# Start-up of the first normalization (gain broadcast, scaling and splitting of the first x tiles) and the placement of small PE steps in late units

A Trainium2 kernel in raw Bass, reviewed for correctness before it was run.

## The reference

~~~python
import math, functools
import jax, jax.numpy as jnp
from jax import lax
import numpy as np
D_MODEL = 1024
BATCH = 1
SEQ = 512
DEPTH = 1
DEC_BATCH = 8
DEC_SEQ = 4
PAST_LEN = 1024
PAGE_SIZE = 128
D_A = D_MODEL // 2
G_A = 4
C_G = D_A // G_A
CHUNK = 128
HEAD_DIM = 64
H_G = 8
GROUPS = ((128, 1), (512, 4), (2048, 16))
N_GROUPS = 3
N_HEADS_B = H_G * N_GROUPS
D_QKV = N_HEADS_B * HEAD_DIM
D_B_OUT = H_G * HEAD_DIM
N_KEYS = 129
SUB_BLOCK = 128
ROT_DIM = HEAD_DIM // 4
ROPE_THETA = 500000.0
D_FF = 4 * D_MODEL
D_PLE = 256
D_IN = 2 * D_A + 3 * D_QKV + 2 * D_MODEL
EPS = 1e-6
NEG = -1e30
kernel_name = "gated_gmlp_dilated_attn_decoder_step"
def _rmsnorm(x, g):
    xf = x.astype(jnp.float32)
    y = xf * lax.rsqrt(jnp.mean(xf * xf, axis=-1, keepdims=True) + EPS) * g.astype(jnp.float32)
    return y.astype(x.dtype)
def _rotary(x, pos):
    half = ROT_DIM // 2
    inv = ROPE_THETA ** (-jnp.arange(half, dtype=jnp.float32) * 2.0 / ROT_DIM)
    ang = pos.astype(jnp.float32)[:, None] * inv[None, :]
    cos = jnp.cos(ang)[:, None, :]
    sin = jnp.sin(ang)[:, None, :]
    x1 = x[..., :half].astype(jnp.float32)
    x2 = x[..., half:ROT_DIM].astype(jnp.float32)
    rot = jnp.concatenate([x1 * cos - x2 * sin, x2 * cos + x1 * sin], axis=-1).astype(x.dtype)
    return jnp.concatenate([rot, x[..., ROT_DIM:]], axis=-1)
def _chunk_mix_prompt(u, v, w_s, b_s):
    B, S, _ = u.shape
    ws = jnp.tril(w_s.astype(jnp.float32))
    vc = v.astype(jnp.float32).reshape(B, S // CHUNK, CHUNK, G_A, C_G)
    mix = jnp.einsum('gts,bcsgd->bctgd', ws, vc) + b_s.astype(jnp.float32).T[None, None, :, :, None]
    return (u.astype(jnp.float32) * mix.reshape(B, S, D_A)).astype(u.dtype)
def _chunk_mix_sample(u, v, w_s, b_s):
    B, T, _ = u.shape
    ws = jnp.tril(w_s.astype(jnp.float32))[:, :T, :T]
    vc = v.astype(jnp.float32).reshape(B, T, G_A, C_G)
    mix = jnp.einsum('gts,bsgd->btgd', ws, vc) + b_s.astype(jnp.float32)[:, :T].T[None, :, :, None]
    return (u.astype(jnp.float32) * mix.reshape(B, T, D_A)).astype(u.dtype)
def _dilated_group_prompt(q, k, v, d):
    B, S, H, Dh = q.shape
    span = SUB_BLOCK * d
    L = -(-S // span) * span
    nb = L // span
    def to_blocks(t):
        t = jnp.pad(t.astype(jnp.float32), ((0, 0), (0, L - S), (0, 0), (0, 0)))
        t = t.reshape(B, L // d, d, H, Dh).transpose(0, 2, 1, 3, 4)
        return t.reshape(B, d, nb, SUB_BLOCK, H, Dh)
    def with_prev(t):
        prev = jnp.pad(t[:, :, :-1], ((0, 0), (0, 0), (1, 0), (0, 0), (0, 0), (0, 0)))
        return jnp.concatenate([prev, t], axis=3)
    qb = to_blocks(q)
    kk = with_prev(to_blocks(k))
    vv = with_prev(to_blocks(v))
    s = jnp.einsum('brnqhd,brnkhd->brnhqk', qb, kk) / math.sqrt(Dh)
    i = jnp.arange(SUB_BLOCK)[:, None]
    j = jnp.arange(2 * SUB_BLOCK)[None, :]
    rel = SUB_BLOCK + i - j
    band = (rel >= 0) & (rel <= N_KEYS - 1)
    exists = (jnp.arange(nb)[:, None, None] > 0) | (j >= SUB_BLOCK)[None]
    mask = (band[None] & exists)[None, None, :, None]
    s = jnp.where(mask, s, NEG)
    m = jnp.max(s, axis=-1, keepdims=True)
    e = jnp.exp(s - m)
    den = jnp.sum(e, axis=-1, keepdims=True)
    o = jnp.einsum('brnhqk,brnkhd->brnhqd', e, vv) / den
    lse = (m + jnp.log(den))[..., 0]
    o = o.transpose(0, 1, 2, 4, 3, 5).reshape(B, d, L // d, H, Dh)
    o = o.transpose(0, 2, 1, 3, 4).reshape(B, L, H, Dh)[:, :S]
    lse = lse.transpose(0, 1, 2, 4, 3).reshape(B, d, L // d, H)
    lse = lse.transpose(0, 2, 1, 3).reshape(B, L, H)[:, :S]
    return o, lse
def _dilated_group_sample(q, k, v, kv_buf, d):
    T = q.shape[1]
    Wb = kv_buf.shape[2]
    kk = jnp.concatenate([kv_buf[:, 0], k.astype(kv_buf.dtype)], axis=1)
    vv = jnp.concatenate([kv_buf[:, 1], v.astype(kv_buf.dtype)], axis=1)
    idx = Wb + jnp.arange(T)[:, None] - jnp.arange(N_KEYS)[None, :] * d
    valid = idx >= 0
    idx = jnp.maximum(idx, 0)
    kg = kk[:, idx].astype(jnp.float32)
    vg = vv[:, idx].astype(jnp.float32)
    s = jnp.einsum('bthd,btjhd->bhtj', q.astype(jnp.float32), kg) / math.sqrt(q.shape[-1])
    s = jnp.where(valid[None, None], s, NEG)
    m = jnp.max(s, axis=-1, keepdims=True)
    e = jnp.exp(s - m)
    den = jnp.sum(e, axis=-1, keepdims=True)
    o = jnp.einsum('bhtj,btjhd->bhtd', e, vg) / den
    lse = (m + jnp.log(den))[..., 0]
    new_buf = jnp.stack([kk[:, -Wb:], vv[:, -Wb:]], axis=1)
    return o.transpose(0, 2, 1, 3), lse.transpose(0, 2, 1), new_buf
def _combine(outs, lses, dtype):
    w = jax.nn.softmax(jnp.stack(lses, axis=0), axis=0)[..., None]
    o = jnp.sum(w * jnp.stack(outs, axis=0), axis=0)
    return o.reshape(*o.shape[:-2], D_B_OUT).astype(dtype)
def _dilated_prompt(q, k, v):
    S = q.shape[1]
    outs, lses, states = [], [], []
    for gi, (win, dil) in enumerate(GROUPS):
        sl = slice(gi * H_G, (gi + 1) * H_G)
        o, lse = _dilated_group_prompt(q[:, :, sl], k[:, :, sl], v[:, :, sl], dil)
        outs.append(o)
        lses.append(lse)
        wb = min(win, S)
        states.append(jnp.stack([k[:, S - wb:, sl], v[:, S - wb:, sl]], axis=1))
    return _combine(outs, lses, q.dtype), states
def _dilated_sample(q, k, v, bufs):
    outs, lses, states = [], [], []
    for gi, (win, dil) in enumerate(GROUPS):
        sl = slice(gi * H_G, (gi + 1) * H_G)
        o, lse, nb = _dilated_group_sample(q[:, :, sl], k[:, :, sl], v[:, :, sl], bufs[gi], dil)
        outs.append(o)
        lses.append(lse)
        states.append(nb)
    return _combine(outs, lses, q.dtype), states
def _layer(x, pe, pos, g_mix, w_in, g_v, w_s, b_s, g_q, g_k, w_oa, w_ob, w_o,
           g_ffn, w_ff1, w_ff2, g_ple, w_ple_gate, w_ple_proj, mix_a, mix_b):
    lead = x.shape[:-1]
    h = _rmsnorm(x, g_mix)
    z = h @ w_in
    cuts = [D_A, 2 * D_A, 2 * D_A + D_QKV, 2 * D_A + 2 * D_QKV, 2 * D_A + 3 * D_QKV,
            2 * D_A + 3 * D_QKV + D_MODEL]
    u, va, q, k, v, gate_a, gate_b = jnp.split(z, cuts, axis=-1)
    u = jax.nn.gelu(u)
    va = _rmsnorm(jax.nn.gelu(va), g_v)
    a = mix_a(u, va, w_s, b_s)
    q = _rotary(_rmsnorm(q.reshape(*lead, N_HEADS_B, HEAD_DIM), g_q), pos)
    k = _rotary(_rmsnorm(k.reshape(*lead, N_HEADS_B, HEAD_DIM), g_k), pos)
    v = v.reshape(*lead, N_HEADS_B, HEAD_DIM)
    b, kv_states = mix_b(q, k, v)
    merged = jax.nn.sigmoid(gate_a) * (a @ w_oa) + jax.nn.sigmoid(gate_b) * (b @ w_ob)
    x = x + merged @ w_o
    h2 = _rmsnorm(x, g_ffn)
    x = x + jnp.square(jax.nn.relu(h2 @ w_ff1)) @ w_ff2
    gate = jax.nn.sigmoid(_rmsnorm(x, g_ple) @ w_ple_gate)
    x = x + gate * (pe @ w_ple_proj)
    return x, kv_states, va
def setup_inputs(seed: int = 0) -> dict:
    key = jax.random.key(seed)
    ks = jax.random.split(key, 32)
    f32 = jnp.float32
    def nrm(k, shape, scale=1.0):
        return jax.random.normal(k, shape, f32) * scale
    def gain(k, shape):
        return 1.0 + 0.05 * jax.random.normal(k, shape, f32)
    out = {
        "x_prompt": nrm(ks[0], (BATCH, SEQ, D_MODEL)),
        "x_sample": nrm(ks[1], (DEC_BATCH, DEC_SEQ, D_MODEL)),
        "p_prompt": nrm(ks[2], (DEPTH, BATCH, SEQ, D_PLE)),
        "p_sample": nrm(ks[3], (DEPTH, DEC_BATCH, DEC_SEQ, D_PLE)),
        "cache_kv_w128": nrm(ks[4], (DEPTH, DEC_BATCH, 2, min(GROUPS[0][0], PAST_LEN), H_G, HEAD_DIM)),
        "cache_kv_w512": nrm(ks[5], (DEPTH, DEC_BATCH, 2, min(GROUPS[1][0], PAST_LEN), H_G, HEAD_DIM)),
        "cache_kv_w2048": nrm(ks[6], (DEPTH, DEC_BATCH, 2, min(GROUPS[2][0], PAST_LEN), H_G, HEAD_DIM)),
        "g_mix": gain(ks[7], (DEPTH, D_MODEL)),
        "w_in": nrm(ks[8], (DEPTH, D_MODEL, D_IN), D_MODEL ** -0.5),
        "g_v": gain(ks[9], (DEPTH, D_A)),
        "w_s": nrm(ks[10], (DEPTH, G_A, CHUNK, CHUNK), CHUNK ** -0.5),
        "b_s": 1.0 + 0.1 * nrm(ks[11], (DEPTH, G_A, CHUNK)),
        "g_q": gain(ks[12], (DEPTH, HEAD_DIM)),
        "g_k": gain(ks[13], (DEPTH, HEAD_DIM)),
        "w_oa": nrm(ks[14], (DEPTH, D_A, D_MODEL), D_A ** -0.5),
        "w_ob": nrm(ks[15], (DEPTH, D_B_OUT, D_MODEL), D_B_OUT ** -0.5),
        "w_o": nrm(ks[16], (DEPTH, D_MODEL, D_MODEL), D_MODEL ** -0.5),
        "g_ffn": gain(ks[17], (DEPTH, D_MODEL)),
        "w_ff1": nrm(ks[18], (DEPTH, D_MODEL, D_FF), D_MODEL ** -0.5),
        "w_ff2": nrm(ks[19], (DEPTH, D_FF, D_MODEL), D_FF ** -0.5),
        "g_ple": gain(ks[20], (DEPTH, D_MODEL)),
        "w_ple_gate": nrm(ks[21], (DEPTH, D_MODEL, D_MODEL), D_MODEL ** -0.5),
        "w_ple_proj": nrm(ks[22], (DEPTH, D_PLE, D_MODEL), D_PLE ** -0.5),
    }
    return out
def reference(x_prompt, x_sample, p_prompt, p_sample, cache_kv_w128, cache_kv_w512, cache_kv_w2048,
              g_mix, w_in, g_v, w_s, b_s, g_q, g_k, w_oa, w_ob, w_o,
              g_ffn, w_ff1, w_ff2, g_ple, w_ple_gate, w_ple_proj):
    S = x_prompt.shape[1]
    T = x_sample.shape[1]
    pos_p = jnp.arange(S, dtype=jnp.int32)
    pos_s = PAST_LEN + jnp.arange(T, dtype=jnp.int32)
    xp, xs = x_prompt, x_sample
    kvp = ([], [], [])
    kvs = ([], [], [])
    cvp, cvs = [], []
    for l in range(DEPTH):
        lw = (g_mix[l], w_in[l], g_v[l], w_s[l], b_s[l], g_q[l], g_k[l], w_oa[l], w_ob[l], w_o[l],
              g_ffn[l], w_ff1[l], w_ff2[l], g_ple[l], w_ple_gate[l], w_ple_proj[l])
        xp, st_p, va_p = _layer(xp, p_prompt[l], pos_p, *lw,
                                mix_a=_chunk_mix_prompt, mix_b=_dilated_prompt)
        bufs = (cache_kv_w128[l], cache_kv_w512[l], cache_kv_w2048[l])
        xs, st_s, va_s = _layer(xs, p_sample[l], pos_s, *lw,
                                mix_a=_chunk_mix_sample,
                                mix_b=functools.partial(_dilated_sample, bufs=bufs))
        for gi in range(N_GROUPS):
            kvp[gi].append(st_p[gi])
            kvs[gi].append(st_s[gi])
        cvp.append(va_p[:, S - CHUNK:])
        cvs.append(va_s)
    kv128_prompt = jnp.stack(kvp[0], axis=0)
    kv512_prompt = jnp.stack(kvp[1], axis=0)
    kv2048_prompt = jnp.stack(kvp[2], axis=0)
    kv128_sample = jnp.stack(kvs[0], axis=0)
    kv512_sample = jnp.stack(kvs[1], axis=0)
    kv2048_sample = jnp.stack(kvs[2], axis=0)
    chunk_v_prompt = jnp.stack(cvp, axis=0)
    chunk_v_sample = jnp.stack(cvs, axis=0)
    return (xp, xs, kv128_prompt, kv512_prompt, kv2048_prompt,
            kv128_sample, kv512_sample, kv2048_sample, chunk_v_prompt, chunk_v_sample)
_drawn_inputs = setup_inputs
def setup_inputs(seed=0):
    import zlib
    import numpy as np
    out = dict(_drawn_inputs(seed))
    spreads = {}
    factors = {'g_q': 8.0, 'g_ple': 23.658}
    for name, (base, spread) in spreads.items():
        noise = np.random.default_rng([zlib.crc32(name.encode()), seed]).standard_normal(out[name].shape)
        drawn = base * np.exp(spread * noise) if base else spread * noise
        out[name] = __import__('jax').numpy.asarray(drawn.astype(out[name].dtype))
    for name, factor in factors.items():
        out[name] = (out[name] * factor).astype(out[name].dtype)
    return out
~~~

## The kernel before

This version passed the check below.

Parts that the change does not touch are left out, as marked.

~~~python
import numpy as np
import concourse.bass as bass
from concourse import mybir
from contextlib import ExitStack
F32, F32R, BF16 = mybir.dt.float32, mybir.dt.float32r, mybir.dt.bfloat16
ALU, ACT, AX = mybir.AluOpType, mybir.ActivationFunctionType, mybir.AxisListType
D, SEQ, NB, T = 1024, 512, 8, 4
NS = NB * T
NT = SEQ + NS
HALF = NT // 2
H, HD, NG = 8, 64, 3
WIN = (128, 512, 1024)
QKV = H * NG * HD
DA, DPLE, DFF = 512, 256, 4096
KD = D // 128
HP = 2 * KD + 1
EPS, SCALE = 1e-6, HD ** -0.5
GELU_A, GELU_B = 0.044715, 0.7978845608028654
PANELS = []
for _g in range(NG):
    for _kind in ("q", "k", "v"):
        PANELS += [(_kind, _g, 0), (_kind, _g, 1)]
# ... lines 23 to 26 left out
P_FF = len(PANELS)
NATURAL = ("k", "q", "v", "va")
COLS = {"oa": 512, "ob": 512, "pj": 1024}
UNITS = []
# ... lines 31 to 33 left out
U_FF = len(UNITS)
NFF = 4
FF_PANELS, FF_UNITS = 8, 16
P_PG, U_PG = P_FF + NFF * FF_PANELS, U_FF + NFF * FF_UNITS
STAGED = [k not in ("v", "ga", "gb", "pj") for (_, k, _, _, _) in UNITS]
UNIT = {}
for _u, (_p, _kind, _g, _i, _s) in enumerate(UNITS):
    UNIT[_kind, _i * (COLS.get(_kind, 256) // 128) + _s if _kind not in NATURAL else (_g, _i, _s)] = _u
SQ_KINDS = ("k", "q", "va", "u")
# ... lines 43 to 52 left out
GELU = [u for u in range(U_FF) if UNITS[u][1] in ("va", "u")]
def zc(u):
    return sum(STAGED[:u + 1]) + max(0, u + 1 - U_FF)
def panel_end(p):
    if p < P_FF:
        return max(u for u in range(U_FF) if UNITS[u][0] == p) + 1
    return U_FF + 2 * (p - P_FF + 1)
def kqn(u):
# ... lines 61 to 63 left out
def seven(p):
    j, q = divmod(p - P_FF, FF_PANELS)
    return P_FF <= p < P_PG and q < 4 and (j > 0 or q >= 2)
SEVENS = [p for p in range(P_FF, P_PG) if seven(p)]
ALL_PANELS = range(P_PG + 4)
SPLITS, PAIRS = [], []
# ... lines 70 to 72 left out
PRODUCTS = ("p1", "p2", "p5", "p6", "p4", "p3", "p7")
READY, PANEL_START, PAIR_FREE = {}, {}, {}
# ... lines 75 to 86 left out
def raw_set(p):
    j, q = divmod(p - P_FF, FF_PANELS)
    if p < ff_panel(0, 3) or p >= P_PG or j == NFF - 1 and q > 5:
        return 0
    if p == ff_panel(0, 3):
        return 2
    return (p - ff_panel(0, 2)) % 2
def raw_before(p):
    return max((x for x in range(p) if raw_set(x) == raw_set(p)), default=None)
def raw_loads(p):
    return sum(raw_set(x) == raw_set(p) for x in range(p + 1))
def bank_pair(u):
    uu = (u - U_FF) % FF_UNITS
    p = P_FF + (u - U_FF) // 2
    if u >= U_PG or p < ff_panel(0, 2):
        return u % 2
    if seven(p):
        return (2 if (p - P_FF) % 2 == 0 else 0) + u % 2
    return (uu - 8 + 2) % 4
def pair_before(u):
    return max(x for x in range(U_FF - 2, u) if (bank_pair(x) if x >= U_FF else x % 2) == bank_pair(u)) if bank_pair(u) < 2 or any(
        bank_pair(x) == bank_pair(u) for x in range(U_FF, u)) else None
def late_split(s):
    _, kind, _, _, sub = UNITS[s]
    return sub == 0 and (kind in NATURAL or kind == "oa")
def stores_heads(u):
    _, kind, g, _, sub = UNITS[u]
    return sub == 2 or (kind == "k" and not (g == 0 and sub == 0))
PIECES = [(0, 2 * c + x, b) for c in range(H // 2) for b in range(2) for x in range(2)] + [(1, h, 0) for h in range(H)] + [(2, h, 0) for h in range(H)]
PIECE_SLOT = [18 + j for j in range(16)] + [36 + j for j in range(8)] + [54 + j for j in range(8)]
S_AT = {s: j for j, s in enumerate(PIECE_SLOT)}
# ... lines 118 to 121 left out
NEXT_IN_BANK = {j: next((x for x in range(j + 1, len(PIECES)) if score_bank(x) == score_bank(j)), None) for j in range(len(PIECES))}
MASKED_BY_ACT = [x for x in NEXT_IN_BANK.values() if x is not None]
KEYS = (32, 32, 16)
CHUNKS = []
for _g in range(NG):
    for _kind in ("keys", "values"):
        CHUNKS += [(_kind, _g, _j, 2) for _j in range(0, KEYS[_g], 2)] + [(_kind, _g, KEYS[_g], 1)]
NCH = len(CHUNKS)
RING = 5
CHUNKS_IN_SLOT = ("000000000101202202102102102102213122102102102102112111"
                  "112103121010030112010100120313200000000000")
CHUNKS_AT = {_s: int(_n) for _s, _n in enumerate(CHUNKS_IN_SLOT)}
CH_SLOT = [_s for _s in sorted(CHUNKS_AT) for _ in range(CHUNKS_AT[_s])]
assert len(CH_SLOT) == NCH, (len(CH_SLOT), NCH)
CH_AT = {}
for _n, _s in enumerate(CH_SLOT):
    CH_AT.setdefault(_s, []).append(_n)
CH_FIRST = {(k, g): [c[:2] for c in CHUNKS].index((k, g)) for k in ("keys", "values") for g in range(NG)}
CH_LAST = {(k, g): max(n for n, c in enumerate(CHUNKS) if c[:2] == (k, g)) for k in ("keys", "values") for g in range(NG)}
KEYS_END = [CH_SLOT[CH_LAST["keys", g]] for g in range(NG)]
VALUES_END = CH_SLOT[CH_LAST["values", NG - 1]]
def kind_count(n):
    return sum(1 for c in CHUNKS[:n + 1] if c[0] == CHUNKS[n][0])
SLOTS = U_FF
COPY_AT = [s for s in range(0, 96, 3) if s not in (48, 51, 54, 57)] + [97, 99, 100, 102]
V_BACK = {35: (1, 0), 39: (1, 1), 53: (2, 0), 57: (2, 1)}
X_STEPS = {10: (2,), 13: (3,), 14: (4,)}
TJOBS = {}
TINDEX = {}
def _plan_tjobs():
    n = 0
    order = []
    for s in range(SLOTS):
        if s >= 2 and UNITS[s - 2][1] in ("k", "q") and UNITS[s - 2][4] < 2:
            order.append((s, ("qk", s - 2)))
        if s - 1 in S_AT:
            order.append((s, ("pt", S_AT[s - 1])))
        if s == 53:
            order.append((s, ("ws",)))
        if s == 65:
            order += [(s, ("mixs",))] + [(s, ("mix", g)) for g in range(4)]
        if s == KEYS_END[2] + 1:
            order.append((s, ("m1",)))
        if s == KEYS_END[2] + 3:
            order.append((s, ("m2",)))
        if s == VALUES_END + 1:
            order.append((s, ("ds",)))
        if s == VALUES_END + 2:
            order.append((s, ("sb",)))
        if s == 77:
            order += [(s, ("bt", c)) for c in range(2)]
# ... lines 173 to 188 left out
SJOBS = {}
SINDEX = {}
# ... lines 191 to 210 left out
STEPS = {s: small_steps(s) for s in range(SLOTS)}
def build(nc, t):
    ctx = ExitStack()
    with ctx:
        base = (nc.sbuf_base + 31) // 32 * 32
        A_H = 0
        A_W = A_H + 2 * KD * NT * 4
        A_C = A_W + 2 * 4096 + 4 * 8192
        A_QK = A_C + 4 * NT * 4
        A_QK1 = A_QK + KD * NT * 4
        A_V = A_QK1 + KD * NT * 4
        A_O = A_V + KD * NT * 4
        OB = 4 * H * 66 * 4
        A_F = A_O + 3 * OB
        A_X = A_O + KD * NT * 4
        A_R = A_F + 4096 + 8192
        A_S = A_R + RING * 4096
        ends = [0]
        def sb(name, shape, dt, at):
            size = int(np.prod(shape[1:])) * (2 if dt == BF16 else 4)
            ends[0] = max(ends[0], at + size)
            return nc.alloc_sbuf_tensor_at(name, shape, dt, offset=base + at)
        h_hi = sb("h_hi", [128, KD, NT], F32R, A_H)
        h_lo = sb("h_lo", [128, KD, NT], F32R, A_H + KD * NT * 4)
# ... lines 235 to 248 left out
        V = [sb(f"V{g}", [128, 4, H, HD + 1], F32, A_V + 4 * NT * 4 * g) for g in range(2)]
        late = A_V + 4 * NT * 4
        gv_b = sb("gv_b", [128, DA], F32, late)
        bs_b = sb("bs_b", [128, 4, 128], F32, late + 2048)
        wsT = sb("wsT", [128, 4, 128], F32, late + 4096)
        wsS = sb("wsS", [128, 4, NS], F32, late + 8064)[NG * NS:128]
        wsT4 = sb("wsT4", [128, 4, T], F32, late + 8576)[NG * NS:128]
        O_blk = sb("O_blk", [128, 4, H, 66], F32, A_O)
# ... lines 257 to 269 left out
        PT = sb("PT", [128, 2, 512], F32, A_F + 8192)
# ... lines 271 to 289 left out
        A_K = at
# ... lines 291 to 293 left out
        A_T, XB = A_X + KD * NT * 4, 4 * HALF * 4
# ... lines 295 to 322 left out
        def pb(name, shape):
            return ctx.enter_context(nc.psum_tensor(name, shape, F32))
# ... lines 325 to 328 left out
        def sem(name):
            return ctx.enter_context(nc.semaphore(name))
# ... lines 331 to 350 left out
        MERGED = {UNIT["ob", m]: m for m in range(KD)}
# ... lines 352 to 418 left out
        q_rows = nc.dram_tensor("q_rows", [NG, NS, 512], F32, kind="Internal").ap()
        V_STORES = [16, 16 * 4, 16 * 4]
# ... lines 421 to 423 left out
        FIN_STORES = [0, 0, 0]
# ... lines 425 to 454 left out
        def _(sp):
# ... lines 456 to 485 left out
            for a in range(2):
                sp.dma_start(xn[:, a], t["x_prompt"][128 * a:128 * a + 128]).then_inc(x_tile_in[a], 16)
            load_panel(0)
            for a in range(2, 4):
                sp.dma_start(xn[:, a], t["x_prompt"][128 * a:128 * a + 128]).then_inc(x_tile_in[a], 16)
            sp.dma_start(xs[:], t["x_sample"]).then_inc(x_tile_in[4], 16)
            for dst, name in ((identb, "c_identb"), (cs, "c_rot"), (masks, "c_masks"), (tril, "c_tril"), (kmask, "c_kmask")):
# ... lines 493 to 495 left out
            for s in range(SLOTS):
# ... lines 497 to 539 left out
                if s == 86:
                    sp.wait_ge(values_used, kind_count(NCH - 1))
                    sp.dma_start(xn[:], t["x_prompt"].rearrange("(b p) d -> p b d", p=128)).then_inc(x2_in, 16)
                    sp.dma_start(xs[:], t["x_sample"]).then_inc(x2_in, 16)
                if s == 89:
# ... lines 545 to 549 left out
            for m0, m1 in ((0, 4), (4, 7), (7, 8)):
                cols = slice(128 * m0, 128 * m1)
                sp.wait_ge(y_nat, m1)
                sp.dma_start(t["y_sample"][:, cols], xs[:, cols]).then_inc(y_stored, 16)
                if m1 < KD:
                    sp.wait_ge(t_out, TINDEX[("y", m1 - 1)] + 1)
                    sp.dma_start(t["y_prompt"].rearrange("(b p) d -> p b d", p=128)[:, :, cols], xn[:, :, cols]).then_inc(y_stored, 16)
            sp.wait_ge(cache_copied, 16 * (64 + 32 + 16))
            for x in range(3):
# ... lines 559 to 566 left out
        def _(act):
# ... lines 568 to 612 left out
            def stage_slot(u):
# ... lines 614 to 619 left out
                return (n - 1) % 2
            def square_heads(u, rows, at, src, heads, r):
                n = kqn(u)
                if n >= 4:
# ... lines 624 to 629 left out
            def evacuate(u):
# ... lines 631 to 640 left out
                if kind in ("k", "q", "va"):
                    r = stage_slot(u)
                    if sub == 2:
                        nc.scalar.copy(sq[0:NS, r, 256:512], gm[NS:2 * NS, u % 3, 0:256]).then_inc(lo_rows, 1)
                    else:
                        if kind == "va":
# ... lines 647 to 655 left out
                elif kind == "v":
# ... lines 657 to 662 left out
                    else:
                        nc.scalar.copy(Sn[0:NS], gm[NS:2 * NS, u % 3, 0:256]).then_inc(lo_rows, 1)
                    if sub < 2:
                        act.wait_ge(unit_out, u + 1)
# ... lines 667 to 730 left out
            def take_transposes(job):
# ... lines 732 to 764 left out
                elif kind == "ws":
                    nc.scalar.copy(wsT[:], src.rearrange("p (g n) -> p g n", g=4)).then_inc(t_out, 1)
                elif kind == "m1":
                    nc.scalar.copy(mt, src[0:H, 0:128]).then_inc(t_out, 1)
                elif kind == "m2":
# ... lines 770 to 806 left out
            def take_output(j):
                g, hd, pair = PIECES[j]
                O = (O_blk, O1, O2)[g]
# ... lines 810 to 813 left out
                W = HD + 1
# ... lines 815 to 821 left out
                n = kqn(u)
                act.wait_ge(fin_ready, n + 1)
                cols = slice(256 * i, 256 * i + 256)
                dst = t[f"kvs{g}"][:, 0, WIN[g] - T:WIN[g], cols] if qk == "k" else q_rows[g, :, cols]
                act.dma_start(dst, fs).then_inc(fin_stored[2], 16)
            def square_tile(a):
                rows = 128 if a < 4 else NS
                act.wait_ge(x_tile_in[a], 16)
                src = xn[:, a] if a < 4 else xs[:]
                nc.scalar.activation(junk[0:rows], src, ACT.Square, accum_out=st[0:rows, 0, a:a + 1]).then_inc(x_sq, 1)
                act.wait_ge(x_sq, a + 1)
            def tile_hi(a):
                for half in range(2):
                    act.wait_ge(xt_ready, 2 * a + half + 1)
                    nc.scalar.copy(h_hi[:, 4 * half:4 * half + 4, 128 * a:128 * a + 128],
                                   x_bank(a, half).rearrange("p (k n) -> p k n", k=4)).then_inc(h_hi_done, 1)
            def first_hi(hh):
                act.wait_ge(w_landed[0][hh], 16)
                nc.scalar.copy(w_hi[:, 0, hh * 1024:(hh + 1) * 1024], w_raw[:, hh]).then_inc(w_hi_done, 1)
            act.dma_start(g_row[:], t["g_mix"].partition_broadcast(1)).then_inc(g_row_in, 16)
            act.dma_start(ident[:], t["c_ident"]).then_inc(ident_in, 16)
            square_tile(0)
            square_tile(1)
            first_hi(0)
            tile_hi(0)
            first_hi(1)
            tile_hi(1)
            square_tile(2)
            square_tile(3)
            square_tile(4)
            tile_hi(2)
            tile_hi(3)
            act.wait_ge(xt_ready, 9)
            v = psS[:, 0:KD * NS].rearrange("p (k n) -> p k n", k=KD)
            for x in range(2):
                nc.scalar.copy(hs[x][:, :, 0:NS], v[:, 4 * x:4 * x + 4]).then_inc(h_hi_done, 1)
            nc.scalar.copy(h_hi[:, :, SEQ:NT], v).then_inc(h_hi_done, KD - 2)
            for s in range(SLOTS):
                p, kind, g, i, sub = UNITS[s]
                if s >= 1 and UNITS[s - 1][4] == 2 and UNITS[s - 1][1] in ("k", "q", "va"):
                    square_samples(s - 1)
                if s >= 2 and UNITS[s - 2][1] in ("k", "q") and UNITS[s - 2][4] == 2:
                    store_sample_heads(s - 2)
                if s >= 1 and UNITS[s - 1][1] in ("va", "u"):
                    gelu_tanh_of(s - 1)
                if sub == 0 and not late_split(s) and kind != "pj":
                    split_hi(p + 1, (p + 1) % 2, panel_end(p - 1))
                if s - 1 in MERGED:
                    merged_hi(MERGED[s - 1])
# ... lines 871 to 894 left out
                for job in SJOBS.get(s, []):
                    j = job[1]
                    g_, hd, pair = PIECES[j]
                    O = (O_blk, O1, O2)[g_]
# ... lines 899 to 914 left out
                if s == 62:
# ... lines 916 to 919 left out
                    for a in range(5):
                        src = va[:, a] if a < 4 else vas
                        rows = slice(0, 128) if a < 4 else slice(NG * NS, 128)
                        nc.scalar.activation(fin[rows, 0], src, ACT.Square, accum_out=st[rows, 1, a:a + 1]).then_inc(va_sq, 1)
                        act.wait_ge(va_sq, a + 1)
                if s == 64:
# ... lines 926 to 936 left out
            def take_y(m):
                n = TINDEX[("y", m)]
                act.wait_ge(t_ready, n + 1)
                if m < KD - 1:
                    nc.scalar.copy(xs[:, 128 * m:128 * m + 128], psO[0:NS, 0:128]).then_inc(y_nat, 1)
                nc.scalar.copy(xn[:, :, 128 * m:128 * m + 128], psT[:, n % 2].rearrange("p (a n) -> p a n", a=4)).then_inc(t_out, 1)
                if m == KD - 1:
                    act.wait_ge(t_out, n + 1)
                    act.dma_start(t["y_prompt"].rearrange("(b p) d -> p b d", p=128)[:, :, 128 * m:128 * m + 128],
                                  xn[:, :, 128 * m:128 * m + 128]).then_inc(y_stored, 16)
            def hidden_unit(j, uu):
                u = U_FF + j * FF_UNITS + uu
# ... lines 949 to 970 left out
            def hidden_panel(p):
# ... lines 972 to 981 left out
                if not after:
                    raw_hi(p + 1, 0)
                if p != SEVENS[0] and (after or not new):
                    raw_hi(p + 1, 1)
                if new:
# ... lines 987 to 1036 left out
            take_y(KD - 1)
        @block.tensor
        def _(pe):
            def small_step(s, n):
                kind, what = STEPS[s][n]
                if kind == "transposes":
                    transposes(what)
                elif kind == "scores":
                    scores(what)
                else:
                    values(what)
            def between(u, g, groups):
                if u == 0 and g in X_STEPS:
                    for a in X_STEPS[g]:
                        x_transposes(a)
                if u == U_FF and g == 1:
                    norm_spread(0)
                if u == U_PG and g == 4:
                    norm_sum(1)
                if u == U_PG + 1 and g == 2:
                    norm_spread(1)
                if 0 < u < SLOTS and u != UNIT["wo", 0]:
                    n_steps = len(STEPS[u - 1])
                    for n in range(n_steps):
                        at = groups - 1 if STEPS[u - 1][n] == ("transposes", ("m1",)) else max(1, (n + 1) * groups // (n_steps + 1))
                        if at == g + 1:
                            small_step(u - 1, n)
            def panel_split(p, n, k):
                if k * n % 1024 == 0:
                    pe.wait_ge(w_hi_done, 2 * p + k * n // 1024 + 1)
                    pe.wait_ge(w_lo_done, 2 * p + k * n // 1024 + 1)
            def natural_unit(u):
                p, kind, g, i, sub = UNITS[u]
                r, n = p % 2, 256
                if u >= 3:
                    pe.wait_ge(unit_out, u - 2)
                for x in range(2 if sub < 2 else 1):
                    for k in range(KD):
                        if u < 2 and k % 4 == 0:
                            pe.wait_ge(h_lo_done, 4 * u + 2 * x + k // 4 + 1)
                        if sub == 0 and x == 0:
                            panel_split(p, n, k)
                        if sub < 2:
                            tile = slice(128 * (2 * sub + x), 128 * (2 * sub + x) + 128)
                            lh, ll = h_hi[:, k, tile], h_lo[:, k, tile]
                            out = gm[:, u % 3, n * x:n * x + n]
                        wh, wl = w_hi[:, r, k * n:k * n + n], w_lo[:, r, k * n:k * n + n]
                        if sub < 2:
                            nc.tensor.matmul(out, lh, wh, start=k == 0, stop=False)
                            nc.tensor.matmul(out, ll, wh, start=False, stop=False)
                            last = nc.tensor.matmul(out, lh, wl, start=False, stop=k == KD - 1)
                        else:
                            if u == 2:
                                pe.wait_ge(h_lo_done, KD + 1)
                            both, out = hs[k // 4][:, k % 4], gm[0:2 * NS, u % 3, 0:n]
                            nc.tensor.matmul(out, both, wh, start=k == 0, stop=False)
                            last = nc.tensor.matmul(out, both, wl, start=False, stop=k == KD - 1)
# ... lines 1094 to 1120 left out
            def unit(u):
# ... lines 1122 to 1124 left out
                else:
                    b2 = gm[:, 2 * (u % 2):2 * (u % 2) + 2]
                    pe.wait_ge(unit_out, u if UNITS[u - 1][1] in NATURAL and (u - 1) % 3 // 2 == u % 2 else u - 1)
                    n = COLS.get(kind, 256)
# ... lines 1129 to 1149 left out
            def x_transposes(a):
                pe.wait_ge(x_scaled, a + 1)
                if a == 3:
                    pe.wait_ge(h_lo_done, 2)
# ... lines 1154 to 1158 left out
                else:
                    for half in range(2):
                        for k in range(4):
                            c = 128 * (4 * half + k)
                            last = nc.tensor.transpose(x_bank(a, half)[:, 128 * k:128 * k + 128], xn[:, a, c:c + 128], ident[:])
                        last.then_inc(xt_ready, 1)
            def transposes(job):
# ... lines 1166 to 1236 left out
            def scores(job):
# ... lines 1238 to 1250 left out
                else:
                    blocks = []
                    for x in range(2):
                        for y in range(2):
                            b = 2 * pair + x
                            if b - 1 + y >= 0:
                                blocks.append((256 * x + 128 * y, slice(128 * b, 128 * b + 128), slice(128 * (b - 1 + y), 128 * (b + y))))
                for at, qs, ks in blocks:
                    for jj in both:
                        hd = PIECES[jj][1]
                        rows, c = slice(64 * (hd % 2), 64 * (hd % 2) + 64), hd // 2
                        last = nc.tensor.matmul(s_bank(jj)[:, at:at + 128], qT[g % 2][rows, c, qs], kT[g % 2][rows, c, ks],
                                                start=False, stop=at == blocks[-1][0], skip_group_check=True)
                        if at == blocks[-1][0]:
                            last.then_inc(s_ready, 1)
            def values(j):
# ... lines 1267 to 1274 left out
                W = HD + 1
# ... lines 1276 to 1293 left out
            def norm_spread(n):
                pe.wait_ge(n_diag, n + 1)
                nc.tensor.matmul(psS[:], ones[:], sqf[:, 0, 0:SEQ], start=True, stop=True)
                nc.tensor.matmul(psO[:, 0:NS], ones[0:NS, :], sqf[0:NS, 0, SEQ:NT], start=True, stop=True).then_inc(n_sum, 1)
            def y_transposes(m):
                if m < KD - 1:
                    pe.wait_ge(z_used, zc(U_PG + m))
                n = TINDEX[("y", m)]
                pe.wait_ge(t_out, n - 1)
                for a in range(4):
                    if m == KD - 1 and a % 2 == 0:
                        pe.wait_ge(half_x, a // 2 + 1)
                    nc.tensor.transpose(psT[:, n % 2, 128 * a:128 * a + 128], xT[:, m, 128 * a:128 * a + 128], ident[:])
                if m >= 1:
                    pe.wait_ge(y_nat, m)
                nc.tensor.transpose(psO[0:NS, 0:128], xT[:, m, SEQ:NT], ident[:]).then_inc(t_ready, 1)
            def busy(n):
                for _ in range(n):
                    nc.tensor.matmul(gm[:, 3, 0:128], ones[:], ones[:], start=True, stop=True)
            pe.wait_ge(zeroed, 1)
            busy(4)
            pe.wait_ge(g_row_in, 16)
            for half in range(2):
                nc.tensor.matmul(gm[:, half, :], ones[0:1], g_row[:, 512 * half:512 * half + 512], start=True, stop=True).then_inc(g_spread, 1)
            busy(7)
            pe.wait_ge(ident_in, 16)
            x_transposes(0)
            busy(2)
            x_transposes(1)
            pe.wait_ge(gx_done, 2)
            for s in range(SLOTS):
                if s == UNIT["wo", 0]:
                    for n in range(len(STEPS[s - 1])):
                        small_step(s - 1, n)
                unit(s)
                if s == UNIT["pj", 3]:
                    norm_sum(0)
            def weights_in(p):
                pe.wait_ge(w_hi_done, SPLITS[p] + 2)
                pe.wait_ge(w_lo_done, SPLITS[p] + 2)
                return PAIRS[p] // 2 % 2
            def pair_free(u):
                if pair_before(u) is not None:
                    pe.wait_ge(unit_out, pair_before(u) + 1)
            def product(p, name, bank, w, x, start):
                for k in range(4):
                    for wx, xx in ((0, 0), (0, 1), (1, 0)):
                        last = nc.tensor.matmul(bank[:, 0:HALF], w[wx][:, k], x[xx][:, k], start=start and k == 0 and wx == xx,
                                                stop=k == 3 and wx == 1, skip_group_check=True)
                last.then_inc(unit_ready, 1)
            def seven_products(p):
                n, u, s = SEVENS.index(p), U_FF + 2 * (p - P_FF), PAIRS[p]
# ... lines 1346 to 1423 left out
        def _(dve):
# ... lines 1425 to 1430 left out
            def split_lo(pp, r):
                for hh in range(2):
                    dve.wait_ge(w_hi_done, pp * 2 + (hh + 1))
                    cols = slice(hh * 1024, hh * 1024 + 1024)
                    vec.tensor_tensor(w_lo[:, r, cols], w_raw[:, hh], w_hi[:, r, cols].bitcast(F32),
                                      ALU.subtract).then_inc(w_lo_done, 1)
            def half_lo(pp, hh):
                cols = slice(hh * 1024, hh * 1024 + 1024)
                dve.wait_ge(w_hi_done, pp * 2 + (hh + 1))
# ... lines 1440 to 1535 left out
            def scale_heads(u):
# ... lines 1537 to 1540 left out
                a, c = root_place(n)
                vec.tensor_tensor(f, f, bc(st[heads_rows(u), a, c:c + 4 * nt], 2, HD), ALU.mult).then_inc(fin_ready, 1)
            def join_samples(u):
                _, kind, g, i, sub = UNITS[u]
# ... lines 1545 to 1548 left out
                else:
                    dst, lo = z[0:NS, r, 0:256], sq[0:NS, r, 256:512]
                vec.tensor_tensor(dst, gm[0:NS, u % 3, 0:256], lo, ALU.add).then_inc(unit_out, 1)
            def gelu_shape(u):
                kind, sub = UNITS[u][1], UNITS[u][4]
# ... lines 1554 to 1576 left out
            def take_scores(job):
# ... lines 1578 to 1580 left out
                O = (O_blk, O1, O2)[g]
# ... lines 1582 to 1586 left out
                else:
                    m, sv = O[:, 2 * pair:2 * pair + 2, hd, 65], s_bank(j).rearrange("p (a n) -> p a n", a=2)
                vec.tensor_reduce(m, sv, AX.X, ALU.max, negate=True).then_inc(max_ready, 1)
            def heads(ap):
                return ap.rearrange("p x (h d) -> p x h d", d=HD)
# ... lines 1592 to 1598 left out
            def mask_weights(g):
# ... lines 1600 to 1606 left out
                if g == 0:
                    link(vec.tensor_reduce(sm[:, 0], v, AX.X, ALU.max))
                else:
                    link(vec.tensor_reduce(sm[:, 1], v, AX.X, ALU.max))
                    link(vec.tensor_tensor(sm[:, 1], sm[:, 0], sm[:, 1], ALU.max))
                    link(vec.tensor_tensor(sm[:, 4], sm[:, 0], sm[:, 1], ALU.subtract))
                    link(vec.tensor_copy(sm[:, 0], sm[:, 1]))
# ... lines 1614 to 1642 left out
            def norm_mean(n):
                dve.wait_ge(n_sum, 2 * n + 1)
                link(vec.tensor_scalar(st[:, 0, 16:20], psO[:, 0:4], 1.0 / D, EPS, ALU.mult, ALU.add))
                vec.tensor_scalar(st[0:NS, 0, 20:21], psO[0:NS, 4:5], 1.0 / D, EPS, ALU.mult, ALU.add).then_inc(n_ms, 1)
            def norm_diagonals(n):
                dve.wait_ge(n_pow, n + 1)
                link(vec.tensor_tensor(sqf[:, 0, 0:SEQ].rearrange("p (a n) -> p a n", a=4), bc(ident[:], 1, 4),
                                       bc(st[:, 0, 16:20], 2, 128), ALU.mult))
                vec.tensor_scalar(sqf[0:NS, 0, SEQ:NT], ident[0:NS, 0:NS], st[0:NS, 0, 20:21], None, ALU.mult).then_inc(n_diag, 1)
            def norm_rows(n):
                dve.wait_ge(n_sum, 2 * n + 2)
# ... lines 1654 to 1662 left out
                dve.wait_ge(unit_ready, READY[u])
                vec.tensor_tensor(z[:, r].rearrange("p (n c) -> p n c", n=2), banks(u)[:, :, 0:HALF],
                                  rb[:].rearrange("p (n c) -> p n c", n=2), ALU.mult).then_inc(unit_out, 1)
                dve.wait_ge(unit_out, u + 1)
            def low_gates():
                wait_values(dve, 2)
                for gg in range(4):
                    dve.wait_ge(ab_hi, gg + 1)
                    dve.wait_ge(mix_done, gg + 2)
                    vec.tensor_tensor(x2_lo[:, gg], uT[:, gg], x2_hi[:, gg].bitcast(F32), ALU.subtract).then_inc(ab_lo, 1)
            def scale_tile(a):
                rows = 128 if a < 4 else NS
                v = xn[:, a] if a < 4 else xs[:]
                dve.wait_ge(x_rstd, a + 1)
                vec.scalar_tensor_tensor(out=v, in0=v, scalar=st[0:rows, 0, a:a + 1], in1=gx_b[0:rows], op0=ALU.mult,
                                         op1=ALU.mult).then_inc(x_scaled, 1)
            def tile_half_lo(a, half):
                dve.wait_ge(h_hi_done, 2 * a + half + 1)
                at = (slice(None), slice(4 * half, 4 * half + 4), slice(128 * a, 128 * a + 128))
                vec.tensor_tensor(h_lo[at], x_bank(a, half).rearrange("p (k n) -> p k n", k=4), h_hi[at].bitcast(F32),
                                  ALU.subtract).then_inc(h_lo_done, 1)
            def tile_lo(a):
                for half in range(2):
                    tile_half_lo(a, half)
            for half in range(2):
                dve.wait_ge(g_spread, half + 1)
                vec.tensor_copy(gx_b[:, 512 * half:512 * half + 512], gm[:, half, :]).then_inc(gx_done, 1)
            dve.wait_ge(gx_done, 2)
            scale_tile(0)
            scale_tile(1)
            for half in range(2):
                tile_half_lo(0, half)
                half_lo(0, half)
            tile_lo(1)
            scale_tile(2)
            scale_tile(3)
            scale_tile(4)
            tile_lo(2)
            tile_lo(3)
            dve.wait_ge(h_hi_done, 2 * KD)
            v = psS[:, 0:KD * NS].rearrange("p (k n) -> p k n", k=KD)
            for x in range(2):
                link(vec.tensor_tensor(hs[x][:, :, NS:2 * NS], v[:, 4 * x:4 * x + 4], hs[x][:, :, 0:NS].bitcast(F32), ALU.subtract))
            vec.tensor_tensor(h_lo[:, :, SEQ:NT], v, h_hi[:, :, SEQ:NT].bitcast(F32), ALU.subtract).then_inc(h_lo_done, 1)
            for s in range(SLOTS):
                p, kind, g, i, sub = UNITS[s]
                tail = s >= 1 and UNITS[s - 1][1] in ("k", "q") and UNITS[s - 1][4] == 2
                tail_gelu = s >= 1 and UNITS[s - 1][1] == "va" and UNITS[s - 1][4] == 2
                if tail_gelu:
                    gelu_inner(s - 1)
                if s >= 1 and UNITS[s - 1][1] in ("va", "u"):
                    gelu_outer(s - 1)
                if s == 66:
                    low_gates()
                if sub == 0 and not late_split(s) and kind != "pj":
                    split_lo(p + 1, (p + 1) % 2)
                if kind == "pj" and sub in (0, 5):
                    half_lo(P_FF, sub // 5)
                if s == 63:
                    dve.wait_ge(va_rstd, 1)
                    dve.wait_ge(const2_in, CONSTS2)
                    for a in range(4):
                        vec.scalar_tensor_tensor(out=va[:, a], in0=va[:, a], scalar=st[:, 1, a:a + 1], in1=gv_b[:],
                                                 op0=ALU.mult, op1=ALU.mult).then_inc(va_done, 1)
                    vec.scalar_tensor_tensor(out=vas, in0=vas, scalar=st[NG * NS:128, 1, 4:5], in1=gv_b[NG * NS:128],
                                             op0=ALU.mult, op1=ALU.mult).then_inc(va_done, 1)
                if s == 64:
                    dve.wait_ge(o_out, 32)
                    m0, m1, m2 = (flat(O)[:, :, 65] for O in (O0, O1, O2))
                    link(vec.tensor_tensor(mx[:], m0, m1, ALU.min))
                    link(vec.tensor_tensor(mx[:], mx[:], m2, ALU.min))
                    for gg, m in enumerate((m0, m1, m2)):
                        last = vec.tensor_tensor(al[:, gg], mx[:], m, ALU.subtract)
                        if gg < 2:
# ... lines 1737 to 1750 left out
                if s == 72:
                    dve.wait_ge(al_exp, 1)
                    dve.wait_ge(o_moved, 256)
                    W = HD + 1
# ... lines 1755 to 1772 left out
                if s == KEYS_END[2] + 2:
                    dve.wait_ge(t_out, TINDEX[("m1",)] + 1)
                    link(vec.tensor_reduce(mm[:].rearrange("p (b t) -> p b t", t=T), mt.rearrange("p (b c t) -> p b t c", b=NB, c=4),
                                           AX.X, ALU.max))
                    vec.tensor_copy(mx8.rearrange("p (b c t) -> p b c t", b=NB, c=4),
                                    bc(mm[:].rearrange("p (b t) -> p b t", t=T), 2, 4)).then_inc(top_row, 1)
# ... lines 1779 to 1798 left out
                if kind in ("k", "q"):
                    rotate_heads(s)
                if kind == "u" or kind == "va" and sub < 2:
                    gelu_inner(s)
                if kind == "oa":
# ... lines 1804 to 1972 left out
        def _(pool):
# ... lines 1974 to 1985 left out
            for a in range(5):
                pool.wait_ge(x_sq, a + 1)
                v = st[0:128 if a < 4 else NS, 0, a:a + 1]
                link(gp.tensor_scalar(v, v, 1.0 / D, EPS, ALU.mult, ALU.add))
                inverse_root(v).then_inc(x_rstd, 1)
            pool.wait_ge(const_in, CONSTS)
            gp.tensor_scalar(gq_b[:], gq_b[:], SCALE, None, ALU.mult).then_inc(gain_scaled, 1)
# ... lines 1993 to 2022 left out
            def norm_inverse(n):
                pool.wait_ge(n_ms, n + 1)
                link(inverse_root(st[:, 0, 16:20]))
                inverse_root(st[0:NS, 0, 20:21]).then_inc(n_pow, 1)
            for s in range(SLOTS):
                p, kind, g, i, sub = UNITS[s]
# ... lines 2029 to 2034 left out
                if kind in ("k", "q"):
# ... lines 2036 to 2042 left out
                    link(gp.tensor_scalar(v, v, EPS, None, ALU.add))
                    gp.tensor_tensor(v, v, mhalf[at, 0:4 * nt], ALU.pow).then_inc(rstd_ready, 1)
                for n in range(RING, NCH):
                    if s == CH_SLOT[n - RING] + 1 and CHUNKS[n][1] == 2:
# ... lines 2047 to 2126 left out
_OUTS = [("y_prompt", (1, SEQ, D)), ("y_sample", (NB, T, D))] + \
# ... lines 2128 to 2130 left out
def kernel(**inputs):
# ... lines 2132 to 2135 left out
    for name, value in list(inputs.items()) + list(constants().items()):
        a = np.ascontiguousarray(value)
        arrays[f"in_{name}"] = a
        ap[name] = nc.dram_tensor(f"in_{name}", a.shape, mybir.dt.from_np(a.dtype), kind="ExternalInput").ap()
    for name, shape in _OUTS:
        ap[name] = nc.dram_tensor(f"out_{name}", shape, F32, kind="ExternalOutput").ap()
# ... lines 2142 to 2166 left out
~~~

## The change

The change shortens the start of the kernel. VectorE scales x tiles 0 and 1 with the gain read straight from the PSUM broadcast, while ScalarE copies that broadcast to `gx_b` for the remaining tiles, so the first transposes need not wait for the copy. The PE warm-up matmuls are cut to fit the shorter wait. The small transposes, scores and values of slots 59 to 61, and the `sb` step, move to the last groups of their unit so that PE reaches them when their inputs are ready.

~~~diff
--- before.py
+++ after.py
@@ -144,8 +144,9 @@
     return sum(1 for c in CHUNKS[:n + 1] if c[0] == CHUNKS[n][0])
 SLOTS = U_FF
 COPY_AT = [s for s in range(0, 96, 3) if s not in (48, 51, 54, 57)] + [97, 99, 100, 102]
 V_BACK = {35: (1, 0), 39: (1, 1), 53: (2, 0), 57: (2, 1)}
+LATE_STEPS = (59, 60, 61)
 X_STEPS = {10: (2,), 13: (3,), 14: (4,)}
 TJOBS = {}
 TINDEX = {}
 def _plan_tjobs():
@@ -842,8 +843,11 @@
             act.dma_start(ident[:], t["c_ident"]).then_inc(ident_in, 16)
             square_tile(0)
             square_tile(1)
             first_hi(0)
+            for half in range(2):
+                act.wait_ge(g_spread, half + 1)
+                nc.scalar.copy(gx_b[:, 512 * half:512 * half + 512], gm[:, half]).then_inc(gx_done, 1)
             tile_hi(0)
             first_hi(1)
             tile_hi(1)
             square_tile(2)
@@ -1057,9 +1061,10 @@
                     norm_spread(1)
                 if 0 < u < SLOTS and u != UNIT["wo", 0]:
                     n_steps = len(STEPS[u - 1])
                     for n in range(n_steps):
-                        at = groups - 1 if STEPS[u - 1][n] == ("transposes", ("m1",)) else max(1, (n + 1) * groups // (n_steps + 1))
+                        late = u - 1 in LATE_STEPS or STEPS[u - 1][n][1] in (("m1",), ("sb",))
+                        at = groups - n_steps + n if late else max(1, (n + 1) * groups // (n_steps + 1))
                         if at == g + 1:
                             small_step(u - 1, n)
             def panel_split(p, n, k):
                 if k * n % 1024 == 0:
@@ -1314,12 +1319,12 @@
             busy(4)
             pe.wait_ge(g_row_in, 16)
             for half in range(2):
                 nc.tensor.matmul(gm[:, half, :], ones[0:1], g_row[:, 512 * half:512 * half + 512], start=True, stop=True).then_inc(g_spread, 1)
-            busy(7)
+            busy(2)
             pe.wait_ge(ident_in, 16)
             x_transposes(0)
-            busy(2)
+            busy(1)
             x_transposes(1)
             pe.wait_ge(gx_done, 2)
             for s in range(SLOTS):
                 if s == UNIT["wo", 0]:
@@ -1683,18 +1688,19 @@
                                   ALU.subtract).then_inc(h_lo_done, 1)
             def tile_lo(a):
                 for half in range(2):
                     tile_half_lo(a, half)
-            for half in range(2):
-                dve.wait_ge(g_spread, half + 1)
-                vec.tensor_copy(gx_b[:, 512 * half:512 * half + 512], gm[:, half, :]).then_inc(gx_done, 1)
+            dve.wait_ge(g_spread, 2)
+            for a in range(2):
+                dve.wait_ge(x_rstd, a + 1)
+                v = xn[:, a].rearrange("p (n c) -> p n c", n=2)
+                vec.scalar_tensor_tensor(out=v, in0=v, scalar=st[:, 0, a:a + 1], in1=gm[:, 0:2], op0=ALU.mult,
+                                         op1=ALU.mult).then_inc(x_scaled, 1)
+            half_lo(0, 0)
+            tile_lo(0)
+            half_lo(0, 1)
+            tile_lo(1)
             dve.wait_ge(gx_done, 2)
-            scale_tile(0)
-            scale_tile(1)
-            for half in range(2):
-                tile_half_lo(0, half)
-                half_lo(0, half)
-            tile_lo(1)
             scale_tile(2)
             scale_tile(3)
             scale_tile(4)
             tile_lo(2)
~~~

## The check

The check is the build for the chip, then a run in the instruction-level simulator with its race detector on. The run must end, and the outputs must be finite and agree with the reference within bounds. The ways it can end:

A. it passes
B. a data race: two accesses to the same memory (SBUF, PSUM or DRAM) that nothing orders, a PSUM bank conflict among them
C. a semaphore race: a wait that different increments can meet, or an increment or clear that is not ordered with a wait and can change what the wait sees
D. deadlock or hang: instructions wait on each other for ever, whether the build finds the cycle, the simulator stops, or the run times out
E. NaN or inf turns up in an output or on the way
F. wrong values: finite, but they differ from the reference by more than the check allows
G. a read of memory that was never written or still holds another tile's data, or an access out of bounds
H. the build refuses the kernel: no space, an operand or instruction that the hardware rules do not allow, or a check of the builder such as low-precision accumulation
I. the chip stops the program with an error

## The review, before the run

**`gm[:, 0:2]`, RAW.** PE writes both gain halves and raises `g_spread` once per half. VectorE waits `g_spread, 2` before reading both banks. ScalarE waits `half + 1` before reading each one.

**`gm[:, 0:2]`, WAR.** Unit 0 overwrites bank 0 and unit 1 overwrites bank 1. `pe.wait_ge(gx_done, 2)` now covers only the ScalarE copies. VectorE's reads are covered separately. `x_transposes(0)` and `x_transposes(1)` wait `x_scaled, a + 1`, both run before the unit loop, and `x_scaled` is raised by the very instructions that read `gm`. `busy` writes only `gm[:, 3, 0:128]`, so the lower counts touch no data.

**Same banks read by two engines: the place of least trust.** Nothing orders ScalarE's `nc.scalar.copy(gx_b..., gm[:, half])` against VectorE's two `scalar_tensor_tensor` reads of `gm[:, 0:2]`. ScalarE reaches its copies after `square_tile(1)` and `first_hi(0)`. VectorE's pass over tile 1 starts after that square and two small Pool ops, and lasts about 1.1 µs for 1024 fp32. The two can overlap.

The Trainium skill's PSUM page says a read against a read in the same bank and quadrant raises a collision on silicon. The bytes do not change, so this is no race in the usual sense. It fails here only if the detector counts two unordered reads of one bank.

**`gx_b`.** ScalarE is now its writer. VectorE's next reader is `scale_tile(2)`, behind `dve.wait_ge(gx_done, 2)`. `gx_done` still gets exactly two increments, all from one engine.

**`xn[:, a]` and `st`.** The in-place scaling waits `x_rstd, a + 1`. Pool raises that after `x_sq`, which ScalarE raises after reading the tile and after waiting for its DMA. This matches `scale_tile`.

**Operands.** `xn[:, a]` viewed as [128, 2, 512] matches `gm[:, 0:2]`. Only one tensor input is in PSUM and the scalar is [128, 1] in SBUF. The kernel already reads two banks in one instruction, as in `banks(u)[:, :, 0:HALF]`. All of it is fp32, so the numbers are unchanged.

**Deadlock at the start.**
- ScalarE runs `first_hi(0)`, two copies, `tile_hi(0)`, `first_hi(1)`, `tile_hi(1)`.
- VectorE runs two scalings, `half_lo(0, 0)` (`w_hi_done` 1), `tile_lo(0)` (`h_hi_done` 1 and 2), `half_lo(0, 1)` (`w_hi_done` 2), `tile_lo(1)` (`h_hi_done` 3 and 4).
- PE needs `x_scaled` 1 and 2, which VectorE raises before any of those waits, so no cycle forms.
- The order of `h_lo_done` and of `w_lo_done` is unchanged, so unit 0's waits and the `h_lo_done, 2` wait for tile 3 mean the same.

**Late steps.** `at = groups - n_steps + n` gives `groups - n_steps` up to `groups - 1`. The old `m1` already used `groups - 1`, so that group exists. All steps of slots 59 to 61 are late together, so their order holds. They run in units 60 to 62, still before the end of the unit. The panel waits inside those units are met by splits from slots 57 and 60.

The chunk table gives `KEYS_END[2]` = 79 and `VALUES_END` = 84, so `m1` belongs to slot 80 and `sb` to slot 86. Each could swap with a neighbour only if another non-late step followed it in its slot, which would disturb the `TINDEX` order. The visible plan puts nothing else there, but part of the plan is hidden. For an integer `what` of a values step, the `in` test is simply false.

**Uninitialised reads.** Both gain halves are fully written with `start=True` before use.

Chances: A 62%, B 26%, C 2%, D 4%, E 0.5%, F 3%, G 1%, H 1%, I 0.5%.

Forecast: A

## The result

The version failed with a data race.

~~~text
PsumBankConflict: PSUM bank conflict (core 0): DVE READ(gm) and the earlier Activation READ(gm) both use PSUM bank 0, partitions 0-31, and nothing orders them: the earlier instruction is Activation instruction #6 and engine DVE is only synchronized with Activation instructions through #3. Two engines may not access one 2048-byte PSUM bank within the same 32-partition quadrant at the same time, reads included and whether or not their bytes overlap (here partitions 0-127 on Activation and 0-127 on DVE): the bank is one single-ported RAM per partition and the hardware does not arbitrate. On trn2 the NEFF runs to completion and NRT reports TRAINIUM_NC_ERROR_TYPE_PSUM_COLLISION (NRT_EXEC_COMPLETED_WITH_ERR, code 1004), a colliding read can return corrupted data and a colliding Activation or DVE write is mostly dropped; measured for every pairing of a PE write, an Activation read or write and a DVE read or write in one block, clean across quadrants and across banks. Order the two with a semaphore wait, or put them on different banks. (neuron-cc's scheduler fences such pairs, in a pass concourse does not run; Tile serializes the accesses to each PSUM bank.)
Prior Instruction I-854 : ACT TensorCopy wait:S[g_spread]>=1 out=[dt.float32@gx_b_90_set:[[1024, 128], [1, 512]]] in=[dt.float32@gm_set:[[2048, 128], [1, 512]]]  update:S[gx_done]++1
Current Instruction I-11975 : DVE TensorScalarPtr wait:S[x_rstd]>=1 out=[dt.float32@xn_95_set:[[4096, 128], [1, 1024]]] in=[dt.float32@xn_95_set:[[4096, 128], [1, 1024]], dt.float32@st_132_set:[[64, 128], [1, 1]], dt.float32@gm_set:[[2048, 128], [1, 1024]]] op0=AluOpType.mult reverse0=False op1=AluOpType.mult reverse1=False apply_transpose=False is_tensor_scalar_addr=False is_scalar_tensor_tensor=True is_tensor_tensor_scan=False negate_second_output=False  update:S[x_scaled]++1
~~~

## The repair

A later version passed the same check. Against the failing version:

~~~diff
--- before.py
+++ after.py
@@ -838,25 +838,25 @@
                                    x_bank(a, half).rearrange("p (k n) -> p k n", k=4)).then_inc(h_hi_done, 1)
             def first_hi(hh):
                 act.wait_ge(w_landed[0][hh], 16)
                 nc.scalar.copy(w_hi[:, 0, hh * 1024:(hh + 1) * 1024], w_raw[:, hh]).then_inc(w_hi_done, 1)
             act.dma_start(g_row[:], t["g_mix"].partition_broadcast(1)).then_inc(g_row_in, 16)
             act.dma_start(ident[:], t["c_ident"]).then_inc(ident_in, 16)
             square_tile(0)
             square_tile(1)
             first_hi(0)
-            for half in range(2):
-                act.wait_ge(g_spread, half + 1)
-                nc.scalar.copy(gx_b[:, 512 * half:512 * half + 512], gm[:, half]).then_inc(gx_done, 1)
             tile_hi(0)
             first_hi(1)
             tile_hi(1)
             square_tile(2)
+            act.wait_ge(x_scaled, 2)
+            for half in range(2):
+                nc.scalar.copy(gx_b[:, 512 * half:512 * half + 512], gm[:, 2 + half]).then_inc(gx_done, 1)
             square_tile(3)
             square_tile(4)
             tile_hi(2)
             tile_hi(3)
             act.wait_ge(xt_ready, 9)
             v = psS[:, 0:KD * NS].rearrange("p (k n) -> p k n", k=KD)
             for x in range(2):
                 nc.scalar.copy(hs[x][:, :, 0:NS], v[:, 4 * x:4 * x + 4]).then_inc(h_hi_done, 1)
             nc.scalar.copy(h_hi[:, :, SEQ:NT], v).then_inc(h_hi_done, KD - 2)
@@ -1308,30 +1308,29 @@
                 for a in range(4):
                     if m == KD - 1 and a % 2 == 0:
                         pe.wait_ge(half_x, a // 2 + 1)
                     nc.tensor.transpose(psT[:, n % 2, 128 * a:128 * a + 128], xT[:, m, 128 * a:128 * a + 128], ident[:])
                 if m >= 1:
                     pe.wait_ge(y_nat, m)
                 nc.tensor.transpose(psO[0:NS, 0:128], xT[:, m, SEQ:NT], ident[:]).then_inc(t_ready, 1)
             def busy(n):
                 for _ in range(n):
-                    nc.tensor.matmul(gm[:, 3, 0:128], ones[:], ones[:], start=True, stop=True)
+                    nc.tensor.matmul(gm[:, 0, 0:128], ones[:], ones[:], start=True, stop=True)
             pe.wait_ge(zeroed, 1)
             busy(4)
             pe.wait_ge(g_row_in, 16)
             for half in range(2):
-                nc.tensor.matmul(gm[:, half, :], ones[0:1], g_row[:, 512 * half:512 * half + 512], start=True, stop=True).then_inc(g_spread, 1)
+                nc.tensor.matmul(gm[:, 2 + half], ones[0:1], g_row[:, 512 * half:512 * half + 512], start=True, stop=True).then_inc(g_spread, 1)
             busy(2)
             pe.wait_ge(ident_in, 16)
             x_transposes(0)
             busy(1)
             x_transposes(1)
-            pe.wait_ge(gx_done, 2)
             for s in range(SLOTS):
                 if s == UNIT["wo", 0]:
                     for n in range(len(STEPS[s - 1])):
                         small_step(s - 1, n)
                 unit(s)
                 if s == UNIT["pj", 3]:
                     norm_sum(0)
             def weights_in(p):
                 pe.wait_ge(w_hi_done, SPLITS[p] + 2)
@@ -1687,19 +1686,19 @@
                 vec.tensor_tensor(h_lo[at], x_bank(a, half).rearrange("p (k n) -> p k n", k=4), h_hi[at].bitcast(F32),
                                   ALU.subtract).then_inc(h_lo_done, 1)
             def tile_lo(a):
                 for half in range(2):
                     tile_half_lo(a, half)
             dve.wait_ge(g_spread, 2)
             for a in range(2):
                 dve.wait_ge(x_rstd, a + 1)
                 v = xn[:, a].rearrange("p (n c) -> p n c", n=2)
-                vec.scalar_tensor_tensor(out=v, in0=v, scalar=st[:, 0, a:a + 1], in1=gm[:, 0:2], op0=ALU.mult,
+                vec.scalar_tensor_tensor(out=v, in0=v, scalar=st[:, 0, a:a + 1], in1=gm[:, 2:4], op0=ALU.mult,
                                          op1=ALU.mult).then_inc(x_scaled, 1)
             half_lo(0, 0)
             tile_lo(0)
             half_lo(0, 1)
             tile_lo(1)
             dve.wait_ge(gx_done, 2)
             scale_tile(2)
             scale_tile(3)
             scale_tile(4)
~~~

## Which parts matter

Each of these was run through the same check:

- the repair without its part at lines 1328 to 1328 (from `pe.wait_ge(gx_done, 2)`) of the failing version: passed the check
- only the part of the repair at lines 847 to 849 (from `for half in range(2):`) of the failing version: deadlocked ("DeadlockException: Deadlock detected! / simulate(): machine quiescent with 20 timeline(s) still parked — deadlock: /   core 0 I-11987: parked on SemWait { wait: SyncWait { sync_type: semaphore, id: 181, ant_name: Some("gx_done"), wait_mode: sem_ge_imm, wait_value: Some(2), wait_reg: None }, receive_overhead_ns: 11 }")
- only the part of the repair at lines 1317 to 1317 (from `nc.tensor.matmul(gm[:, 3, 0:128], ones[:], ones[:], start=True, stop=T`) of the failing version: failed with a data race ("PsumBankConflict: PSUM bank conflict (core 0): Activation READ(gm) and the earlier PE WRITE(gm) both use PSUM bank 0, partitions 0-31, and nothing orders them: the earlier instruction is PE instruction #8 and engine Activation is only synchronized with PE instructions through #5. Two engines may not access one 2048-byte PSUM bank within the same 32-partition quadrant at the same time, reads included and whether or not their bytes overlap (here partitions 0-127 on PE and 0-127 on Activation): the bank is one single-ported RAM per partition and the hardwar")
- only the part of the repair at lines 1322 to 1322 (from `nc.tensor.matmul(gm[:, half, :], ones[0:1], g_row[:, 512 * half:512 * `) of the failing version: read memory that it had not written, or went out of bounds ("RuntimeError: Attempt to read data for psum tensor gm (id: 1) accessed memory that's uninitialized")
- only the part of the repair at lines 1696 to 1696 (from `vec.scalar_tensor_tensor(out=v, in0=v, scalar=st[:, 0, a:a + 1], in1=g`) of the failing version: failed with a data race ("PsumBankConflict: PSUM bank conflict (core 0): DVE READ(gm) and the earlier PE WRITE(gm) both use PSUM bank 3, partitions 0-31, and nothing orders them: the earlier instruction is PE instruction #8 and engine DVE is only synchronized with PE instructions through #6. Two engines may not access one 2048-byte PSUM bank within the same 32-partition quadrant at the same time, reads included and whether or not their bytes overlap (here partitions 0-127 on PE and 0-127 on DVE): the bank is one single-ported RAM per partition and the hardware does not arbitrate.")
- the repair without its part at lines 847 to 849 (from `for half in range(2):`) of the failing version: read memory that it had not written, or went out of bounds ("RuntimeError: Attempt to read data for psum tensor gm (id: 1) accessed memory that's partially uninitialized")

## Why

**The fault.** The change gave the PSUM banks of the gain broadcast a second reader. Before it, only VectorE read `gm[:, half, :]`, through `vec.tensor_copy(gx_b[...], gm[:, half, :])`, and the scalings then read `gx_b` from SBUF. After it, ScalarE copies `gm[:, half]` into `gx_b`, and VectorE reads `gm[:, 0:2]` as `in1` of its two `scalar_tensor_tensor` instructions. No wait stands between the two engines.

**What VectorE has waited for.** Its first scaling follows `dve.wait_ge(g_spread, 2)`, which orders it after PE's broadcast and not after ScalarE's copies, and `dve.wait_ge(x_rstd, a + 1)`. Pool raises `x_rstd` after `pool.wait_ge(x_sq, a + 1)`, and ScalarE raises `x_sq` in `square_tile`. For `a = 0` this reaches back to `square_tile(0)` and no further.

The tool's numbers fit. Counting the printed ScalarE instructions, two `dma_start`, `square_tile(0)`, `square_tile(1)`, the copy in `first_hi(0)` and the copy of half 0, the square of tile 0 is #3 and the first gain copy is #6. The tool says VectorE is synchronized through #3 and meets #6 in bank 0. The wait `x_rstd >= 1` in the message marks tile 0. Tile 1 would reach only `square_tile(1)`, #4, so it is no better ordered.

In the other direction, ScalarE's copies wait for `g_spread`, which PE raises, and no wait printed ahead of them is met by a VectorE scaling. They therefore do not follow VectorE's reads either. `gx_done` orders the copies against later work, `scale_tile(2)` and PE's units, and not against the first two scalings.

**What removes it.** The new `act.wait_ge(x_scaled, 2)` ahead of the copies does. `x_scaled` is raised by the very VectorE instructions that read `gm`, so both have completed before ScalarE reads those banks. This is a real ordering, not a silenced check. It closes no cycle: VectorE's two scalings need `g_spread`, the squares of tiles 0 and 1 and Pool's `x_rstd` made from them, and none of these waits for the copies.

**What goes with it.** The copies move to a later place in ScalarE's order, and the gain moves to banks 2 and 3. These parts hang together, as the runs show:
- Removing the old copies alone leaves nothing that raises `gx_done`, and the run ends with an instruction parked on `gx_done >= 2`. The excerpt does not name its engine.
- Keeping the old copies beside the rest of the repair reads partly unwritten PSUM, because banks 0 and 1 no longer hold the gain.
- Moving only the gain matmul also reads unwritten PSUM.
- Moving only VectorE's operand to `gm[:, 2:4]` collides with PE's `busy` writes to bank 3.
- Moving only `busy` to bank 0 makes PE write a bank that ScalarE reads.

So `busy` has to change banks with the gain, but the bank move by itself does not order ScalarE and VectorE.

Dropping `pe.wait_ge(gx_done, 2)` has nothing to do with the fault, since the repair passed with that wait kept. The late placement of PE steps, the shorter `busy` counts and VectorE's new order of `half_lo` and `tile_lo` stay unchanged in the version that passed.

**Not settled.** No run shows the new wait alone. A smaller repair that the printed code supports keeps banks 0 and 1 and puts `act.wait_ge(x_scaled, 2)` in front of the copies where they stand (not run). The bank move then looks like a matter of letting unit 0 start without the late copies, which no run measures.

## On a chip

Yes, if the two reads overlap in time: the Trainium skill's PSUM page reports that overlapping ScalarE and VectorE reads of one bank and quadrant raise `PSUM_COLLISION` (status 1004), and that colliding readers mostly get wrong data. Here that could put wrong gains into `gx_b` or wrong values into the scaled `xn` tiles. Nothing shown measures this kernel on a chip.

## The review in hindsight

The review found the place, named it as deserving the least trust, and still forecast A, with B at 26%. The step that went wrong reads "The bytes do not change, so this is no race in the usual sense. It fails here only if the detector counts two unordered reads of one bank."

It assumed that two reads are harmless to data and that the detector might skip them. The list of outcomes already put "a PSUM bank conflict among them" under B. The PSUM page that the review cited includes reads against reads and says colliding readers mostly get wrong data. The review took the error from that page and left out the damage.

The missing order could be read from the code. `g_spread` orders each reader after PE's matmuls and not after the other reader, `x_rstd` reaches back on ScalarE only to the squares, and the gain copies come after those squares. The review itself wrote "Nothing orders" and "The two can overlap", which already met the condition for B.

The overlap argument looked only at tile 1. Tile 0 reads the same two banks with an earlier ScalarE tie, and it is the one the tool reported.

## What to carry to other kernels

When a change gives a PSUM bank a second reading engine, look for a semaphore edge between the two readers, not only from the writer to each. On trn2 reads by two engines of one bank and quadrant at the same time are a conflict; the PSUM page reports it, and the checker refuses such a pair when nothing orders it. Follow each reader's waits back to the last instruction of the other engine that they cover, and compare it with the instruction that touches the bank. When a buffer moves to other banks, move every writer and reader together and check what else, such as warm-up matmuls, writes the new banks.
